# A change to a kernel

A Trainium2 kernel in raw Bass. Each change is traced through the code before it is run; then its result is given, and at the end why.

## The inputs

From the reference program:

~~~python
D_MODEL = 1024
BATCH = 1
SEQ = 512
DEPTH = 2
HEAD_DIM = 64
MLA_HEADS = 8
MLA_NOPE = 64
MLA_ROPE = 32
MLA_V = 64
MLA_Q_LORA = 384
MLA_KV_LORA = 256
ROPE_THETA = 10000.0
MOBA_HEADS = 8
MOBA_BLOCK = 256
MOBA_TOPK = 3
MOBA_QCHUNK = 32
SB_HEADS = 16
Q_BLOCK = 128
NUM_BUCKETS = 32
MAX_DISTANCE = 128
RMS_EPS = 1e-6
D_FF = -(-8 * D_MODEL // (3 * 256)) * 256
N_EVEN = (DEPTH + 1) // 2
N_ODD = DEPTH // 2
AB_IN = MLA_Q_LORA + MLA_KV_LORA + MLA_ROPE + 3 * MOBA_HEADS * HEAD_DIM
AB_OUT = MLA_HEADS * MLA_V + MOBA_HEADS * HEAD_DIM
SB_WIDTH = SB_HEADS * HEAD_DIM
kernel_name = 'hybrid_mla_moba_stickbreaking'
_drawn_inputs = setup_inputs
def setup_inputs(seed: int = 0) -> dict:
    key = jax.random.key(seed)
    ks = jax.random.split(key, 17)
    def nrm(k, shape, fan_in):
        return jax.random.normal(k, shape, jnp.float32) * (fan_in ** -0.5)
    def gain(k, shape):
        return 1.0 + 0.05 * jax.random.normal(k, shape, jnp.float32)
    return {
        'x': jax.random.normal(ks[0], (BATCH, SEQ, D_MODEL), jnp.float32),
        'mix_pre_g': gain(ks[1], (DEPTH, D_MODEL)),
        'mix_post_g': gain(ks[2], (DEPTH, D_MODEL)),
        'ffn_pre_g': gain(ks[3], (DEPTH, D_MODEL)),
        'ffn_post_g': gain(ks[4], (DEPTH, D_MODEL)),
        'ab_w_in': nrm(ks[5], (N_EVEN, D_MODEL, AB_IN), D_MODEL),
        'mla_q_norm_g': gain(ks[6], (N_EVEN, MLA_Q_LORA)),
        'mla_w_uq': nrm(ks[7], (N_EVEN, MLA_Q_LORA, MLA_HEADS * (MLA_NOPE + MLA_ROPE)), MLA_Q_LORA),
        'mla_kv_norm_g': gain(ks[8], (N_EVEN, MLA_KV_LORA)),
        'mla_w_ukv': nrm(ks[9], (N_EVEN, MLA_KV_LORA, MLA_HEADS * (MLA_NOPE + MLA_V)), MLA_KV_LORA),
        'ab_w_out': nrm(ks[10], (N_EVEN, AB_OUT, D_MODEL), AB_OUT),
        'rel_bias': 0.5 * jax.random.normal(ks[11], (NUM_BUCKETS, MOBA_HEADS), jnp.float32),
        'sb_w_qkv': nrm(ks[12], (N_ODD, D_MODEL, 3 * SB_WIDTH), D_MODEL),
        'sb_w_out': nrm(ks[13], (N_ODD, SB_WIDTH, D_MODEL), SB_WIDTH),
        'ffn_w_gate_up': nrm(ks[14], (DEPTH, D_MODEL, 2 * D_FF), D_MODEL),
        'ffn_w_down': nrm(ks[15], (DEPTH, D_FF, D_MODEL), D_FF),
    }
def setup_inputs(seed=0):
    import zlib
    import numpy as np
    out = dict(_drawn_inputs(seed))
    spreads = {}
    factors = {}
    for name, (base, spread) in spreads.items():
        noise = np.random.default_rng([zlib.crc32(name.encode()), seed]).standard_normal(out[name].shape)
        drawn = base * np.exp(spread * noise) if base else spread * noise
        out[name] = jnp.asarray(drawn.astype(out[name].dtype))
    for name, factor in factors.items():
        out[name] = (out[name] * factor).astype(out[name].dtype)
    return out
~~~

## The kernel

This version passes the check below. Parts that the changes do not touch are left out, as marked.

~~~python
import math
from contextlib import ExitStack
import numpy as np
import concourse.bass as bass
from concourse import mybir
F32 = mybir.dt.float32
F32R = mybir.dt.float32r
BF16 = mybir.dt.bfloat16
ALU = mybir.AluOpType
ACT = mybir.ActivationFunctionType
P = 128
T = 512
TT = T // P
D = 1024
KD = D // P
# ... lines 16 to 19 left out
HD = 64
ROPE = 32
QL, KVL = 384, 256
KQ, KKV = QL // P, KVL // P
MLA_QH = HD + ROPE
MLA_SCALE = float(MLA_QH) ** -0.5
SCALE = float(HD) ** -0.5
# ... lines 27 to 29 left out
MLA_PAIRS, MOBA_PAIRS, SB_PAIRS = 4, 4, 8
# ... lines 31 to 33 left out
COL_AT = {0: 0, 1: 512, 3: 896, 2: 1024}
CW = 1280
NSLOT = 3
# ... lines 37 to 43 left out
CH_SB = CH_DN0 + 3 * KD
CH_OUT1 = CH_SB + 3 * SB_PAIRS
# ... lines 46 to 53 left out
G_MIX_PRE, G_MIX_POST, G_FFN_PRE, G_FFN_POST, G_Q, G_KV, G_ROWS = 0, 16, 32, 48, 64, 67, 69
# ... lines 55 to 60 left out
def bucket_onehot():
    rel = 511 - np.arange(640)
    exact = NBUCKET // 2
    big = exact + (np.log(np.maximum(rel, exact).astype(np.float32) / np.float32(exact))
# ... lines 65 to 78 left out
def layer0_items():
    groups = []
# ... lines 81 to 90 left out
def bass_hybrid_two_layers(nc, x, mix_pre_g, mix_post_g, ffn_pre_g, ffn_post_g, ab_w_in,
# ... lines 92 to 95 left out
    bias_t = nc.dram_tensor("bias_by_distance", [8, P, 640], F32, kind="Internal")
    bias_row = nc.dram_tensor("bias_rows", [8, 640], F32, kind="Internal")
# ... lines 98 to 109 stand in the diff
        p, e = hh // 2, hh % 2
        if e:
            vt = groups[p + 1][-1] if p + 1 < len(groups) else None
            return [vt] + (groups[p + 2][0:2] if p + 2 < len(groups) else [None, None])
        if p + 1 >= len(groups):
            return [None] * 3
        g = groups[p + 1]
        return [g[2], None, g[3]] if len(g) == 5 else [g[2], None, None]
    ctx = ExitStack()
    with ctx:
        def sem(name):
# ... lines 121 to 153 stand in the diff
            oAh = sb(at0, "oA_hi", [P, 4, T], F32R)
            oAl = sb(at0, "oA_lo", [P, 4, T], F32R)
# ... lines 156 to 170 left out
            with ExitStack() as s:
                mq = [sb(s, f"mla_{n}", [P, 2, T], F32R) for n in ("q_hi", "q_lo")] \
# ... lines 173 to 180 left out
                r_kv = sb(s, "r_kv", [P, T])
# ... lines 182 to 193 left out
        with ExitStack() as s:
# ... lines 195 to 198 left out
            lsp = sb(s, "softplus", [P, 2, CW])
            nsh = sb(s, "nsp_hi", [P, 2, CW], F32R)
# ... lines 201 to 206 stand in the diff
            return ps[:, b, :]
        def banks(b):
            return ps[:, b:b + 3, :].rearrange("p b n -> p (b n)")
        SC, PT, O_BANK, P_BANK = banks(0), banks(3), 6, 7
# ... lines 211 to 213 left out
        raw_in = [sem(f"raw_in{n}") for n in range(NSLOT)]
# ... lines 215 to 217 left out
        w_hi, w_lo, w_used = sem("w_hi_done"), sem("w_lo_done"), sem("w_used")
# ... lines 219 to 239 left out
        pj_mm, pj_read, pj_hi, pj_lo = sem("proj_product"), sem("proj_bank_read"), sem("proj_hi"), sem("proj_lo")
        rp_odd = sem("rope_odd_rows")
        rp_sw, rp_cos, rp_sin, rp_done = sem("rope_swapped"), sem("rope_cos"), sem("rope_sin"), sem("rope_done")
        kr_hi, kr_lo = sem("k_rope_hi"), sem("k_rope_lo")
# ... lines 244 to 256 left out
        c_done, w_exp, sw_hi, sw_lo = sem("stick_sums"), sem("stick_exp"), sem("stick_hi"), sem("stick_lo")
        sv_done, so_hi_s, so_lo_s = sem("sb_pv_done"), sem("sb_o_hi"), sem("sb_o_lo")
        so_read = sem("sb_o_bank_read")
# ... lines 260 to 267 left out
        def load(sp, c, src, kt, cols, stride=None):
            if c.c0 >= NSLOT:
                sp.wait_ge(w_lo, c.n - NSLOT + 1)
# ... lines 271 to 284 left out
        def split_hi(act, c, also=None):
            if c.c0 >= CH_END:
                return
            if also:
                act.wait_ge(*also)
            act.wait_ge(raw_in[c.slot], 16 * (c.turn + 1))
            if c.c0 >= NSLOT:
                act.wait_ge(w_used, c.n - NSLOT + 1)
            w = width(c.c0)
            act.activation(wh[:, c.slot, 0:w], raw[:, c.slot, 0:w], ACT.Copy).then_inc(w_hi, 1)
        def split_lo(dve, c):
            if c.c0 >= CH_END:
                return
            dve.wait_ge(w_hi, c.n + 1)
            w = width(c.c0)
            dve.tensor_tensor(wl[:, c.slot, 0:w], raw[:, c.slot, 0:w], wh[:, c.slot, 0:w].bitcast(F32),
                              ALU.subtract).then_inc(w_lo, 1)
# ... lines 302 to 305 left out
        def project(pe, o, c, kt, stride, at, m, xh, xl, first=0, total=None, x_ready=None, inside=None,
                    inside_at=None):
            total = total or kt
            for k in range(kt):
# ... lines 310 to 312 left out
                last = mm3(o, wh[:, c.slot, s], wl[:, c.slot, s], xh[:, first + k, :], xl[:, first + k, :],
# ... lines 314 to 324 left out
        def stat_pe(pe, k, b, added, last=None, h=None):
# ... lines 326 to 349 left out
        def stat_dve(dve, k, b, dst, h=None):
            dve.wait_ge(st_rms, k + 1)
            nc.vector.reciprocal(rinv[:, span(h)], rms[:, span(h)]).then_inc(st_rinv, 1)
            dve.wait_ge(st_rinv, k + 1)
            if k:
                dve.wait_ge(st_bc, k)
            for t in tokens(h):
                last = nc.vector.tensor_scalar(diag[:, t, :], ident[:, :], rinv[:, t:t + 1], None, ALU.mult)
            last.then_inc(st_diag, 1)
            if dst is not None:
                stat_copy_dve(dve, k, b, dst)
        def stat_copy_dve(dve, k, b, dst):
            dve.wait_ge(st_bc, k + 1)
            nc.vector.tensor_copy(dst[:, :], bank(b)).then_inc(st_r, 1)
# ... lines 364 to 402 left out
        def f_pe(pe, chunks, fn, n, operands, f0, b):
# ... lines 404 to 407 left out
            for c, kt in chunks:
                pe.wait_ge(w_lo, c.n + 1)
                for k in range(kt):
                    s = slice(k * P, (k + 1) * P)
                    xh, xl = operands(pe, at)
                    last = mm3(bank(b), wh[:, c.slot, s], wl[:, c.slot, s], xh, xl,
# ... lines 414 to 426 left out
        def f_act_half(act, product, b, h, n, added, last=False):
# ... lines 428 to 447 left out
        OUT_BANKS = {CH_OUT0: (7, 0, 1, 2, 6), CH_OUT1: (7, 6, 0, 1, 2)}
# ... lines 449 to 451 left out
        def out_part(pe, ch, n, o_at, k0, k1):
            c = Chunk(ch + n)
            if k0 == 0:
                pe.wait_ge(w_lo, c.n + 1)
            for k in range(k0, k1):
                s = slice(k * P, (k + 1) * P)
                last = mm3(bank(OUT_BANKS[ch][n]), wh[:, c.slot, s], wl[:, c.slot, s], *o_at(k),
                           start=(k == 0), stop=(k == KD - 1))
            if k1 == KD:
                last.then_inc(w_used, 1)
# ... lines 462 to 736 left out
        def dn_sp(sp, ch, w):
            def tile(n0, i):
                for (c, kt), (k0, _) in zip(dn_chunks(ch, n0, i), DN_PARTS):
                    rows = w[k0 * P:(k0 + kt) * P, :]
# ... lines 741 to 902 left out
        ROPE_ROWS = slice(HD, HD + ROPE)
        ODD_ROPE = slice(HD - ROPE, HD)
        k_rope = logits[:, 1, 0:T]
        def rope_rows_dve(dve, x, number, scaled, rows=ROPE_ROWS):
            dve.wait_ge(*scaled)
            if number:
                dve.wait_ge(rp_done, number)
            nc.vector.stream_shuffle(rt[rows, 0, :], x[rows, :],
                                     [(j + ROPE // 2) % ROPE for j in range(ROPE)]).then_inc(rp_sw, 1)
        def rope_rows_pool(pool, x, number, scaled, rows=ROPE_ROWS):
            pool.wait_ge(*scaled)
            if number:
                pool.wait_ge(rp_done, number)
            nc.gpsimd.tensor_tensor(rt[rows, 1, :], x[rows, :], cs[rows, 0, :], ALU.mult).then_inc(rp_cos, 1)
            pool.wait_ge(rp_sw, number + 1)
            nc.gpsimd.tensor_tensor(rt[rows, 0, :], rt[rows, 0, :], cs[rows, 1, :], ALU.mult).then_inc(rp_sin, 1)
            pool.wait_ge(rp_cos, number + 1)
            pool.wait_ge(rp_sin, number + 1)
            if number == 0:
                x = k_rope
                nc.gpsimd.tensor_tensor(x[ODD_ROPE, :], rt[rows, 0, :], rt[rows, 1, :], ALU.add).then_inc(rp_odd, 1)
                pool.wait_ge(rp_odd, 1)
            nc.gpsimd.tensor_tensor(x[rows, :], rt[rows, 0, :], rt[rows, 1, :], ALU.add).then_inc(rp_done, 1)
        tiles = [tf[:, 0, :], tf[:, 1, :], diag[:, :, :].rearrange("p t n -> p (t n)")]
        def scaled_tile(it):
            return tiles[n_tf(it) % 3]
# ... lines 929 to 936 left out
        def head_of(it):
            return 2 * it[1] + it[2]
        def item_pe(pe, it):
            if it is None:
                return
            kind, p, e, c, first, last = it
            n = order[it[:3]]
            c = Chunk(c) if c is not None else None
            if n >= 7:
                pe.wait_ge(pj_read, n)
            elif n >= 5:
                pe.wait_ge(pj_read, n - 3)
            elif n == 4:
                pe.wait_ge(st_r, ST_R[N_CKV])
            if kind == "vt":
                pe.wait_ge(pj_read, n)
            if first:
                pe.wait_ge(w_lo, c.n + 1)
# ... lines 955 to 967 left out
            mm.then_inc(w_used if last else pj_mm, 1)
        split_at = {}
        for n, it in enumerate(items):
# ... lines 971 to 974 left out
        for it in items:
# ... lines 976 to 983 left out
        def qk_dst(it):
            kind, p, e = it[:3]
            if kind == "mq":
                rows = slice(0, P if e else MLA_QH)
# ... lines 988 to 994 left out
        def buffer_free(eng, it):
            kind, p, e = it[:3]
            if kind[0] == "m":
                h = head_of(it)
                if h >= 2 and kind in ("mq", "mk"):
                    eng.wait_ge(sc_done, 3 * (h - 1))
            elif kind in ("bq", "bk"):
# ... lines 1002 to 1007 stand in the diff
        def item_split_dve(dve, it):
            if it is not None and split_at[it[:3]] is not None:
                split_lo(dve, Chunk(split_at[it[:3]]))
        def item_act(act, it):
            if it is None:
                return
            kind, p, e, c, first, last = it
# ... lines 1015 to 1017 left out
            if kind == "vt":
# ... lines 1019 to 1022 left out
                a, b = v_views(vh, p % 2)
                act.activation(a, src[:, :, 0, :], ACT.Copy)
# ... lines 1025 to 1031 stand in the diff
                return
            (hi, _), rows = qk_dst(it)
# ... lines 1034 to 1040 stand in the diff
                return
            kind, p, e, c, first, last = it
            n = order[it[:3]]
            item_done(dve, it)
            if kind[0] == "m":
                rows = slice(0, MLA_QH if kind == "mq" and e == 0 else P)
                r = r_q if kind == "mq" else r_kv
                scale = MLA_SCALE if kind == "mq" else 1.0
            else:
                rows, r, scale = slice(0, P), r_pre, SCALE if kind == "bq" else 1.0
            vt_before = [i for i in items[:n] if i[0] == "vt"]
            if vt_before:
                dve.wait_ge(pj_mm, inner_order[vt_before[-1][:3]] + 1)
            for i in items[:n]:
                if i[0] != "vt" and tf_of[i[:3]] == tf_of[it[:3]] - 3 and i[:3] in lo_order:
                    dve.wait_ge(pj_lo, lo_order[i[:3]] + 1)
            nc.vector.scalar_tensor_tensor(scaled_tile(it)[rows, :], bank(item_bank(it))[rows, :], scale, r[rows, :],
                                           ALU.mult, ALU.mult).then_inc(pj_read, 1)
            if swap:
# ... lines 1060 to 1066 stand in the diff
                return
            kind, p, e, c, first, last = it
# ... lines 1069 to 1071 left out
            if kind == "vt":
                src = bank(item_bank(it)).rearrange("p (t h n) -> p t h n", t=TT, h=2)
                for x in range(2):
                    ins = nc.vector.tensor_tensor(v_views(vl, p % 2)[x], src[:, :, x, :],
                                                  v_views(vh, p % 2)[x].bitcast(F32), ALU.subtract)
                ins.then_inc(pj_read, 1)
                return
            if kind == "mk":
                for rows, b in mk_dst(p):
                    ins = nc.vector.tensor_tensor(mq[3][rows, b, :], scaled_tile(it)[rows, :],
                                                  mq[2][rows, b, :].bitcast(F32), ALU.subtract)
                ins.then_inc(pj_lo, 1)
                return
            (hi, lo), rows = qk_dst(it)
# ... lines 1086 to 1095 stand in the diff
            p, e = hh // 2, hh % 2
            pe.wait_ge(pj_lo, 1 + max(lo_order[("mk", p, 0)], lo_order[("mq", p, e)]) if p < MLA_PAIRS
                       else 1 + lo_order[("bk", p, 0)])
# ... lines 1099 to 1104 stand in the diff
                rows, b, kb, (qh, ql, kh, kl) = slice(0, P), e, k_buf(p, e), mq
            else:
                rows, b, kb, (qh, ql, kh, kl) = slice(HD * e, HD * e + HD), p % 2, p % 2, bq
            for i in (3, 1, 2, 0):
                w, at, q = P * (i + 1), ROW_AT[i], slice(i * P, (i + 1) * P)
                mm = mm3(SC[:, at:at + w], qh[rows, b, q], ql[rows, b, q], kh[rows, kb, 0:w], kl[rows, kb, 0:w],
                         start=(i != 0), stop=True)
                if i != 2:
                    mm.then_inc(sc_done, 1)
        def scores_dve(dve, hh):
# ... lines 1115 to 1126 left out
            for x, i in enumerate((3, 1, 2, 0)):
# ... lines 1128 to 1130 left out
                ins = nc.vector.tensor_tensor_reduce(logits[:, b, at:at + w], SC[:, at:at + w], add[:, T - w:T], 1.0,
                                                     -3.0e38, ALU.add, ALU.max, mx[:, b, i:i + 1])
            ins.then_inc(sc_read, 1)
            dve.wait_ge(sc_read, hh + 1)
            nc.vector.tensor_scalar(nmx[:, b, :], mx[:, b, :], -1.0, None, ALU.mult).then_inc(mx_neg, 1)
        def exp_act(act, hh):
            b = hh % 2
            act.wait_ge(mx_neg, hh + 1)
            for i in (3, 1, 2, 0):
                w, at = P * (i + 1), ROW_AT[i]
                ins = act.activation(logits[:, b, at:at + w], logits[:, b, at:at + w], ACT.Exp,
                                     bias=nmx[:, b, i:i + 1], accum_out=den[:, b, i:i + 1])
            ins.then_inc(e_done, 1)
        def den_dve(dve, hh):
            dve.wait_ge(e_done, hh + 1)
            nc.vector.reciprocal(rden[:, hh % 2, :], den[:, hh % 2, :]).then_inc(den_inv, 1)
        def norm_act(act, hh):
            b = hh % 2
            act.wait_ge(den_inv, hh + 1)
            for i in (3, 1, 2, 0):
                w, at = P * (i + 1), ROW_AT[i]
                ins = act.activation(logits[:, b, at:at + w], logits[:, b, at:at + w], ACT.Copy,
                                     scale=rden[:, b, i:i + 1])
            ins.then_inc(p_done, 1)
# ... lines 1155 to 1161 stand in the diff
                for i in range(j, TT):
                    mm = nc.tensor.transpose(PT[:, COL_AT[j] + (i - j) * P:COL_AT[j] + (i - j + 1) * P],
                                             logits[:, hh % 2, ROW_AT[i] + j * P:ROW_AT[i] + (j + 1) * P], ident[:, :])
# ... lines 1165 to 1179 left out
            return mm
        def pv_pe(pe, hh):
# ... lines 1182 to 1188 stand in the diff
        def out0_at(k):
            return oh[k], ol[k]
        def o_act(act, p):
            act.wait_ge(pv_done, 2 * p + 2)
            act.activation(oh[p], bank(O_BANK), ACT.Copy).then_inc(o_hi, 1)
# ... lines 1194 to 1200 stand in the diff
            return c
        def sb_bank(p, j):
            return {(0, 0): 6, (0, 1): 7, (0, 2): 5, (1, 0): 4, (1, 1): 3}.get((p, j), P_BANK) \
                if isinstance(p, int) else P_BANK
# ... lines 1205 to 1209 left out
        def early(p):
            return isinstance(p, int) and p <= 1
        def sb_read(p, j):
            if isinstance(p, int) and p == 0:
                return (1, 2, 3, 6)[j]
            if early(p) and j < 2:
                return (4, 5)[j]
            if isinstance(p, int) and p == SB_PAIRS - 1 and j == 3:
                return 4 * p + 4
            return 4 * p + (0, 2, 3, 5)[j]
# ... lines 1220 to 1225 left out
        def sb_project(pe, p, j, inside=None, inside_at=None):
            if not (early(p) and j < 2):
                pe.wait_ge(qj_read, (sb_read(p - 1, 2), sb_read(p, 0), 5 if early(p)
                                     else sb_read(p, 1))[j])
            c = sb_chunk(p, j)
            pe.wait_ge(w_lo, c.n + 1)
            project(pe, bank(sb_bank(p, j)), c, KD, P, 0, P, uh, ul, inside=inside, inside_at=inside_at)\
                .then_inc(w_used, 1)
        def sb_vt_pe(pe, p, par):
            pe.wait_ge(qj_read, sb_read(p, 2))
            if not early(p):
                pe.wait_ge(so_read, 2 * p - 2)
            elif p == 1:
                pe.wait_ge(qj_read, sb_read(0, 3))
# ... lines 1240 to 1243 left out
        def sb_q_act(act, p, par):
            act.wait_ge(qj_read, sb_read(p, 0))
            if not early(p):
                act.wait_ge(z_done, 2 * p - 2)
            act.activation(sq[0][:, par, :], sb_tile(p, 0), ACT.Copy).then_inc(qj_hi, 1)
        def sb_k_act(act, p, par):
            act.wait_ge(qj_read, sb_read(p, 1))
            if not early(p):
                act.wait_ge(z_done, 2 * p - 2)
            act.activation(sq[2][:, par, :], sb_tile(p, 1), ACT.Copy).then_inc(qj_hi, 1)
# ... lines 1254 to 1256 left out
        def sb_v_act(act, p, par):
# ... lines 1258 to 1261 left out
            for e in range(2):
                ins = act.activation(v_part(par, e, 0), src[:, :, e, :], ACT.Copy)
            ins.then_inc(qj_hi, 1)
        def sb_scale(dve, p, j):
            dve.wait_ge(w_used, sb_chunk(p, j).n + 1)
            if isinstance(p, int) and (p == 0 or (p == 1 and j < 2)):
                if (p, j) == (0, 2):
                    dve.wait_ge(qj_lo, 2)
            else:
                dve.wait_ge(qj_mm, p if j == 2 else p - 1)
                dve.wait_ge(qj_lo, (2 * p, 2 * p + 1, 2 * p + 1)[j])
            nc.vector.scalar_tensor_tensor(sb_tile(p, j), bank(sb_bank(p, j)), -SCALE if j == 0 else 1.0,
                                           r_pre[:, :], ALU.mult, ALU.mult).then_inc(qj_read, 1)
# ... lines 1275 to 1282 left out
        def sb_v_dve(dve, p, par):
            dve.wait_ge(qj_hi, sb_hi(p, 3))
            src = bank(O_BANK).rearrange("p (t h n) -> p t h n", t=TT, h=2)
            for e in range(2):
                ins = nc.vector.tensor_tensor(v_part(par, e, 1), src[:, :, e, :], v_part(par, e, 0).bitcast(F32),
                                              ALU.subtract)
            ins.then_inc(qj_read, 1)
        def z_block(par, e, j, lhs, rhs, start):
            rows, at = slice(HD * e, HD * e + HD), COL_AT[j]
# ... lines 1292 to 1317 left out
        def z_act_exp(act, p, e):
            hh = p * 2 + e
            act.wait_ge(z_done, hh + 1)
            if not (isinstance(p, int) and p == 0):
                act.wait_ge(sw_lo, hh - 1)
# ... lines 1323 to 1334 left out
        def ns_dve_hi(dve, p, e):
            hh = p * 2 + e
            dve.wait_ge(ns_f, hh + 1)
            if not (isinstance(p, int) and p == 0):
                dve.wait_ge(c_done, hh - 1)
            nc.vector.tensor_copy(nsh[:, e, :], lsp[:, e, :]).then_inc(ns_hi, 1)
# ... lines 1341 to 1359 left out
        def w_dve(dve, p, e):
            dve.wait_ge(w_exp, p * 2 + e + 1)
            if not (isinstance(p, int) and p == 0):
                dve.wait_ge(sv_done, 2 * p - 1 + e)
            nc.vector.tensor_copy(swh[:, e, :], lsp[:, e, :]).then_inc(sw_hi, 1)
        def stick_lo(eng, op, p, e):
# ... lines 1366 to 1372 stand in the diff
                pe.wait_ge(so_read, p * 2 + 1)
            for j in range(TT):
                w, at = T - P * j, COL_AT[j]
                for n, x in enumerate((swh, swl)):
                    mm = nc.tensor.matmul(bank(b)[:, P * j:T], sv[:, par, e, j, :], x[:, e, at:at + w],
                                          start=(j == 0 and n == 0), stop=(j == TT - 1 and n == 1),
                                          skip_group_check=True)
            mm.then_inc(sv_done, 1)
# ... lines 1381 to 1384 left out
        def sb_o_act(act, p, e, b):
            act.wait_ge(sv_done, p * 2 + e + 1)
            act.activation(so_at(soh, p, e), bank(b)[head_rows(e), :], ACT.Copy)
            if not (isinstance(p, int) and p == 0):
                act.wait_ge(so_lo_s, p * 2 + e - 1)
            act.activation(sqt[head_rows(e), :], bank(b)[head_rows(1 - e), :], ACT.Copy).then_inc(so_hi_s, 1)
        def sb_o_read(dve, p, e, b):
            dve.wait_ge(so_hi_s, p * 2 + e + 1)
            if not (isinstance(p, int) and p == 0):
                dve.wait_ge(so_lo_s, p * 2 + e - 1)
            nc.vector.tensor_tensor(acc[head_rows(e), :], bank(b)[head_rows(e), :], so_at(soh, p, e).bitcast(F32),
                                    ALU.subtract).then_inc(so_read, 1)
        def sb_o_dve(dve, p, e):
            dve.wait_ge(so_read, p * 2 + e + 1)
            nc.vector.tensor_tensor(so_at(sol, p, e), acc[head_rows(e), :], sqt[head_rows(e), :], ALU.add)\
                .then_inc(so_lo_s, 1)
        def out1_at(k):
            return soh[:, k, :], sol[:, k, :]
        def sb_pair_pe(pe, p, par, first=False, q_next=True, last=False):
            q = 1 - par
            if not first:
# ... lines 1406 to 1452 stand in the diff
            w_act(act, p, 0)
            w_act(act, p, 1)
            if not last:
                sb_v_act(act, p + 1, q)
                if q_next:
# ... lines 1458 to 1502 stand in the diff
            with eng.Fori(0, (SB_PAIRS - 4) // 2) as i:
                pair(eng, i * 2 + 2, 0)
                pair(eng, i * 2 + 3, 1)
            pair(eng, SB_PAIRS - 2, 0, q_next=False)
# ... lines 1507 to 1509 left out
        def _(sp):
# ... lines 1511 to 1526 left out
            for rows in (ROPE_ROWS, ODD_ROPE):
                sp.dma_start(cs[rows, :, :], rope_d.rearrange("a r t -> r a t")).then_inc(tables_in, 16)
            for p in range(MLA_PAIRS):
                c = Chunk(CH_MLA + 2 * p)
                sp.wait_ge(w_lo, c.n - NSLOT + 1)
# ... lines 1532 to 1537 left out
                sp.wait_ge(w_lo, c.n - NSLOT + 1)
# ... lines 1539 to 1564 left out
        def _(pool):
            nc.gpsimd.memset(ones[:, :], 1.0).then_inc(tri_ready, 1)
            pool.wait_ge(tri_ready, 1)
            nc.gpsimd.memset(eps_t[:, :], EPS).then_inc(tri_ready, 1)
# ... lines 1569 to 1596 left out
            pool.wait_ge(sq_added, AD0[N_CKV + 1])
# ... lines 1598 to 1630 left out
        def _(act):
# ... lines 1632 to 1636 left out
            for k in range(KD):
                act.wait_ge(h_ready, k + 1)
                act.activation(uh[:, k, :], hT[:, k, :], ACT.Copy, scale=gains[:, k:k + 1]).then_inc(uh_ready, 1)
                if k in (1, KD - 1):
                    split_hi(act, Chunk(1 if k == 1 else 2))
            for t in range(TT):
# ... lines 1643 to 1645 left out
                act.activation(junk[:, :], xt[:, t, :], ACT.Square, accum_out=ssx[:, t:t + 1]).then_inc(ssx_ready, 1)
# ... lines 1647 to 1652 left out
            act.activation(big[:, :], tri_f[:, :], ACT.Copy, scale=-NEG).then_inc(tri_r_ready, 1)
# ... lines 1654 to 1656 left out
            for n in range(len(IN_TILES)):
# ... lines 1658 to 1662 left out
                k, first = lat_norm[n]
# ... lines 1664 to 1668 left out
                act.activation(hi[:, m, :], tf[:, n % 2, :], ACT.Copy,
                               scale=gains[:, lat_gain[n]:lat_gain[n] + 1]).then_inc(lat_hi, 1)
# ... lines 1671 to 1676 stand in the diff
                rows = ODD_ROPE if b else ROPE_ROWS
# ... lines 1678 to 1691 stand in the diff
                    item_act(act, it)
                if hh % 2:
                    item_act(act, a)
# ... lines 1695 to 1701 left out
                if hh + 2 < NH0:
                    exp_act(act, hh + 2)
                if hh % 2 == 0:
                    item_act(act, a)
# ... lines 1706 to 1712 stand in the diff
                    o_act(act, hh // 2)
            def out_last_half(ch, k):
# ... lines 1715 to 1740 left out
        def _(dve):
            split_lo(dve, Chunk(0))
            dve.wait_ge(x_tr, 1)
            nc.vector.tensor_copy(hT[:, 0, :], bank(0)).then_inc(h_ready, 1)
            dve.wait_ge(gains_tr, 1)
            nc.vector.tensor_copy(gains[:, :], bank(7)[:, 0:G_ROWS]).then_inc(gains_ready, 1)
            dve.wait_ge(gains_ready, 1)
            for k in range(KD + 1):
                if 0 < k < KD:
                    dve.wait_ge(x_tr, k + 1)
                    nc.vector.tensor_copy(hT[:, k, :], bank(k)).then_inc(h_ready, 1)
# ... lines 1752 to 1768 left out
            for n in range(len(IN_TILES)):
# ... lines 1770 to 1774 left out
                rows = slice(0, P) if n < 5 else ROPE_ROWS
# ... lines 1776 to 1781 left out
                if n < 5:
# ... lines 1783 to 1786 left out
                    nc.vector.scalar_tensor_tensor(lo[:, m, :], tf[:, n % 2, :],
                                                   gains[:, lat_gain[n]:lat_gain[n] + 1],
                                                   hi[:, m, :].bitcast(F32), ALU.mult, ALU.subtract)\
                        .then_inc(lat_ready, 1)
            dve.wait_ge(tables_in, 32)
# ... lines 1792 to 1828 stand in the diff
                    den_dve(dve, hh + 1)
                probs_dve(dve, hh)
                if hh % 2:
                    item_split_dve(dve, a)
                else:
# ... lines 1834 to 1840 stand in the diff
                item_scale(dve, c)
                if hh % 2 == 0:
                    item_lo(dve, a)
# ... lines 1844 to 1850 stand in the diff
            out_dve(dve, CH_OUT0)
            res_dve(dve, 0, 0, N_POST_A0, G_MIX_POST, G_FFN_PRE, CH_GU0)
# ... lines 1853 to 1882 left out
        def _(pe):
# ... lines 1884 to 1891 left out
            nc.tensor.transpose(bank(7)[:, 0:G_ROWS], graw[:, :], ident[0:G_ROWS, 0:G_ROWS]).then_inc(gains_tr, 1)
# ... lines 1893 to 1902 left out
            for n in range(2, len(IN_TILES)):
                cols = IN_TILES[n][1]
                c = Chunk(CH_IN + n)
                pe.wait_ge(w_lo, c.n + 1)
                project(pe, bank(n)[0:cols, :], c, KD, P, 0, cols, uh, ul).then_inc(w_used, 1)
# ... lines 1908 to 1915 left out
            item_pe(pe, items[0])
            pe.wait_ge(st_r, ST_R[N_CQ])
            stat_pe(pe, N_CKV, 6, (sq_added, AD0[N_CKV + 1]))
# ... lines 1919 to 1930 stand in the diff
                item_pe(pe, a)
                if hh + 2 < NH0:
                    scores_pe(pe, hh + 2)
                item_pe(pe, b)
                if hh == NH0 - 3:
                    pe.wait_ge(pj_read, len(items))
# ... lines 1937 to 1956 left out
            sb_project(pe, 1, 1, lambda: spread_pe(pe, N_SB, 0), 0)
            pe.wait_ge(st_r, ST_R[N_SB])
            z_first(pe, 0)
            sb_vt_pe(pe, 0, 0)
# ... lines 1961 to 1966 stand in the diff
            last_pe(pe)
_INS = ['x', 'mix_pre_g', 'mix_post_g', 'ffn_pre_g', 'ffn_post_g', 'ab_w_in', 'mla_q_norm_g', 'mla_w_uq',
        'mla_kv_norm_g', 'mla_w_ukv', 'ab_w_out', 'rel_bias', 'sb_w_qkv', 'sb_w_out', 'ffn_w_gate_up', 'ffn_w_down']
# ... lines 1970 to 1988 left out
~~~

## The check

Each version is built for the chip and then run in the instruction-level simulator with its race detector on. The run must end, and the outputs must be finite and agree with the reference within bounds. A version can fail by a data race, a semaphore race, a deadlock, NaN or inf, wrong values, a read of memory that it has not written, or a refusal by the build. The simulator fills memory that was never written with NaN and refuses most reads of bytes that still belong to an earlier tile.

## Change 1, to the kernel above

~~~diff
--- before.py
+++ after.py
@@ -98,12 +98,14 @@
     groups = layer0_items()
     items = [it for g in groups for it in g]
     order = {it[:3]: n for n, it in enumerate(items)}
+    read_at = {it[:3]: n + 1 for n, it in enumerate(items[0:4] + items[5:7] + [items[4]] + items[7:])}
+    vector_items = [it for g in groups for it in ([g[1], g[0]] + g[2:] if g[0][0] == "mq" else g)]
     split_order = {}
-    for it in items:
+    for it in vector_items:
         if it[0] not in ("mv", "bv"):
             split_order[it[:3]] = len(split_order)
     inner_order = {}
-    for it in items:
+    for it in items[0:4] + [items[5], items[4]] + items[6:]:
         if not it[5]:
             inner_order[it[:3]] = len(inner_order)
     def slots_of_step(hh):
@@ -121,33 +123,6 @@
             return ctx.enter_context(nc.semaphore(name))
         def sb(stack, name, shape, dt=F32):
             return stack.enter_context(nc.sbuf_tensor(name, shape, dt))
-        hT = sb(ctx, "residual", [P, KD, T])
-        with ExitStack() as s:
-            h_tok = sb(s, "h_tokens", [P, KD, T])
-        uh = sb(ctx, "u_hi", [P, KD, T], F32R)
-        with ExitStack() as s:
-            F = sb(s, "block_out", [P, KD, T])
-        ul = sb(ctx, "u_lo", [P, KD, T], F32R)
-        raw = sb(ctx, "w_raw", [P, NSLOT, 1024])
-        wh = sb(ctx, "w_hi", [P, NSLOT, 1024], F32R)
-        wl = sb(ctx, "w_lo", [P, NSLOT, 1024], F32R)
-        ident = sb(ctx, "ident", [P, P])
-        ones = sb(ctx, "ones", [P, P])
-        tri_f = sb(ctx, "tri_f", [P, P])
-        negtri = sb(ctx, "negtri", [P, P], F32R)
-        negones = sb(ctx, "negones", [P, P], F32R)
-        identb = sb(ctx, "identb", [P, P], BF16)
-        big = sb(ctx, "big", [P, P], BF16)
-        gains = sb(ctx, "gains", [P, G_ROWS])
-        r_pre = sb(ctx, "r_pre", [P, T])
-        acc = sb(ctx, "sq_sum", [P, T])
-        sqt = sb(ctx, "sq_tile", [P, T])
-        diag = sb(ctx, "diag", [P, TT, P])
-        tf = sb(ctx, "tf", [P, 2, T])
-        rms = sb(ctx, "rms", [P, TT])
-        rinv = sb(ctx, "rinv", [P, TT])
-        ssx = sb(ctx, "ssx", [P, TT])
-        eps_t = sb(ctx, "eps", [P, 1])
         with ExitStack() as at0:
             vh = sb(at0, "v_hi", [P, 2, TT, 192], F32R)
             vl = sb(at0, "v_lo", [P, 2, TT, 192], F32R)
@@ -201,6 +176,34 @@
             nsl = sb(s, "nsp_lo", [P, 2, CW], F32R)
             swh = sb(s, "stick_hi", [P, 2, CW], F32R)
             swl = sb(s, "stick_lo", [P, 2, CW], F32R)
+        sb(ctx, "stage_buffers", [P, 27680])
+        hT = sb(ctx, "residual", [P, KD, T])
+        with ExitStack() as s:
+            h_tok = sb(s, "h_tokens", [P, KD, T])
+        uh = sb(ctx, "u_hi", [P, KD, T], F32R)
+        with ExitStack() as s:
+            F = sb(s, "block_out", [P, KD, T])
+        ul = sb(ctx, "u_lo", [P, KD, T], F32R)
+        raw = sb(ctx, "w_raw", [P, NSLOT, 1024])
+        wh = sb(ctx, "w_hi", [P, NSLOT, 1024], F32R)
+        wl = sb(ctx, "w_lo", [P, NSLOT, 1024], F32R)
+        ident = sb(ctx, "ident", [P, P])
+        ones = sb(ctx, "ones", [P, P])
+        tri_f = sb(ctx, "tri_f", [P, P])
+        negtri = sb(ctx, "negtri", [P, P], F32R)
+        negones = sb(ctx, "negones", [P, P], F32R)
+        identb = sb(ctx, "identb", [P, P], BF16)
+        big = sb(ctx, "big", [P, P], BF16)
+        gains = sb(ctx, "gains", [P, G_ROWS])
+        r_pre = sb(ctx, "r_pre", [P, T])
+        acc = sb(ctx, "sq_sum", [P, T])
+        sqt = sb(ctx, "sq_tile", [P, T])
+        diag = sb(ctx, "diag", [P, TT, P])
+        tf = sb(ctx, "tf", [P, 2, T])
+        rms = sb(ctx, "rms", [P, TT])
+        rinv = sb(ctx, "rinv", [P, TT])
+        ssx = sb(ctx, "ssx", [P, TT])
+        eps_t = sb(ctx, "eps", [P, 1])
         ps = ctx.enter_context(nc.psum_tensor("banks", [P, 8, T], F32))
         brow = logits[0:8, 0, 0:640]
         def bank(b):
@@ -1002,6 +1005,8 @@
                 eng.wait_ge(sc_done, 3 * 2 * max(p - 1, MLA_PAIRS))
             if kind == "vt" and p >= 2:
                 eng.wait_ge(pv_done, 2 * (p - 1))
+        def keys_first(b, c):
+            return (c, b) if b is not None and b[0] == "mq" else (b, c)
         def item_split_act(act, it):
             if it is not None and split_at[it[:3]] is not None:
                 split_hi(act, Chunk(split_at[it[:3]]), ukv(split_at[it[:3]]))
@@ -1025,7 +1030,7 @@
                 act.activation(b, src[:, :, 1, :], ACT.Copy).then_inc(pj_hi, 1)
                 return
             if kind == "mk":
-                act.wait_ge(pj_read, order[it[:3]] + 1)
+                act.wait_ge(pj_read, read_at[it[:3]])
                 for rows, b in mk_dst(p):
                     ins = act.activation(mq[2][rows, b, :], scaled_tile(it)[rows, :], ACT.Copy)
                 ins.then_inc(pj_hi, 1)
@@ -1034,7 +1039,7 @@
             if kind == "mq":
                 act.wait_ge(rp_done, head_of(it) + 2)
             else:
-                act.wait_ge(pj_read, order[it[:3]] + 1)
+                act.wait_ge(pj_read, read_at[it[:3]])
             act.activation(hi, scaled_tile(it)[rows, :], ACT.Copy).then_inc(pj_hi, 1)
         def item_scale(dve, it, swap=True):
             if it is None or it[0] == "vt":
@@ -1060,7 +1065,7 @@
                 item_swap(dve, it)
         def item_swap(dve, it):
             if it[0] == "mq":
-                rope_rows_dve(dve, scaled_tile(it), head_of(it) + 1, (pj_read, order[it[:3]] + 1),
+                rope_rows_dve(dve, scaled_tile(it), head_of(it) + 1, (pj_read, read_at[it[:3]]),
                               ODD_ROPE if it[2] else ROPE_ROWS)
         def item_lo(dve, it):
             if it is None:
@@ -1086,10 +1091,10 @@
             nc.vector.tensor_tensor(lo, scaled_tile(it)[rows, :], hi.bitcast(F32), ALU.subtract).then_inc(pj_lo, 1)
         def item_pool(pool, it):
             if it is not None and it[0] == "mq":
-                rope_rows_pool(pool, scaled_tile(it), head_of(it) + 1, (pj_read, order[it[:3]] + 1),
+                rope_rows_pool(pool, scaled_tile(it), head_of(it) + 1, (pj_read, read_at[it[:3]]),
                                ODD_ROPE if it[2] else ROPE_ROWS)
         lo_order = {}
-        for it in items:
+        for it in vector_items:
             if it[0] in ("mq", "mk", "bq", "bk"):
                 lo_order[it[:3]] = len(lo_order)
         def scores_pe(pe, hh):
@@ -1099,6 +1104,8 @@
             if hh == 0:
                 pe.wait_ge(kr_lo, 1)
                 pe.wait_ge(pad_ready, 6)
+            if hh == 3:
+                pe.wait_ge(kr_lo, 2)
             if hh:
                 pe.wait_ge(sc_read, hh)
             if p < MLA_PAIRS:
@@ -1155,7 +1162,7 @@
         def probs_pe(pe, hh):
             pe.wait_ge(p_done, hh + 1)
             if hh == 0:
-                pe.wait_ge(pj_read, 7)
+                pe.wait_ge(pj_read, read_at[items[6][:3]])
             if hh:
                 pe.wait_ge(pt_lo, hh)
             for j in range(TT):
@@ -1182,7 +1189,7 @@
             p, e = hh // 2, hh % 2
             pe.wait_ge(pt_lo, hh + 1)
             if e == 0:
-                pe.wait_ge(pj_read, order[("vt", p, 0)] + 1)
+                pe.wait_ge(pj_read, read_at[("vt", p, 0)])
                 if p:
                     pe.wait_ge(o_lo, p)
             values(bank(O_BANK), (vh, vl), p % 2, e, pth, ptl, 0).then_inc(pv_done, 1)
@@ -1194,7 +1201,7 @@
         def o_dve(dve, p):
             dve.wait_ge(o_hi, p + 1)
             nc.vector.tensor_tensor(ol[p], bank(O_BANK), oh[p].bitcast(F32), ALU.subtract).then_inc(o_lo, 1)
-        LAST_O_BANKS = (3, 4)
+        LAST_O_BANKS = (4, 3)
         def sb_chunk(p, j):
             c = Chunk(CH_SB + j)
             c.turn, c.n = c.turn + p, c.n + p * 3
@@ -1366,7 +1373,7 @@
             eng.wait_ge(sw_hi, p * 2 + e + 1)
             op(swl[:, e, :], lsp[:, e, :], swh[:, e, :].bitcast(F32), ALU.subtract).then_inc(sw_lo, 1)
         def sb_pv_pe(pe, p, par, e, b, v_read):
-            pe.wait_ge(sw_lo, 2 * SB_PAIRS if isinstance(p, int) and p == SB_PAIRS - 1 else p * 2 + e + 1)
+            pe.wait_ge(sw_lo, p * 2 + e + 1)
             if e == 0:
                 pe.wait_ge(qj_read, v_read)
             elif b == O_BANK:
@@ -1406,47 +1413,55 @@
                 sb_pv_pe(pe, p - 1, q, 0, O_BANK, sb_read(p, 3))
             if last:
                 pe.wait_ge(so_lo_s, 2 * p - 2)
-                out_part(pe, CH_OUT1, 0, out1_at, 3, 5)
+                out_part(pe, CH_OUT1, 0, out1_at, 3, 6)
             elif not first:
                 sb_project(pe, p + 1, 1)
             if not first:
                 sb_pv_pe(pe, p - 1, q, 1, O_BANK, None)
             if last:
-                out_part(pe, CH_OUT1, 0, out1_at, 5, 6)
-                pe.wait_ge(so_lo_s, 2 * p)
-                out_part(pe, CH_OUT1, 1, out1_at, 0, 7)
+                pe.wait_ge(so_read, 2 * p)
+                out_part(pe, CH_OUT1, 1, out1_at, 0, 6)
             else:
                 sb_project(pe, p + 1, 2)
             c_pe(pe, p, 0)
+            if first:
+                sb_project(pe, p + 2, 0)
             c_pe(pe, p, 1)
             if last:
+                pe.wait_ge(so_lo_s, 2 * p)
                 pe.wait_ge(w_exp, 2 * SB_PAIRS - 1)
-                out_part(pe, CH_OUT1, 2, out1_at, 0, 5)
-                for e in range(2):
-                    sb_pv_pe(pe, p, par, e, LAST_O_BANKS[e], sb_read(p, 3))
+                out_part(pe, CH_OUT1, 2, out1_at, 0, 3)
+                sb_pv_pe(pe, p, par, 0, LAST_O_BANKS[0], sb_read(p, 3))
+                out_part(pe, CH_OUT1, 2, out1_at, 3, 6)
+                sb_pv_pe(pe, p, par, 1, LAST_O_BANKS[1], None)
                 return
             sb_vt_pe(pe, p + 1, q)
             if q_next:
-                sb_project(pe, p + 2, 0)
+                if not first:
+                    sb_project(pe, p + 2, 0)
             else:
                 pe.wait_ge(so_lo_s, 6)
                 out_part(pe, CH_OUT1, 0, out1_at, 0, 3)
             z_pair_pe(pe, p + 1, q)
         def sb_pair_act(act, p, par, first=False, q_next=True, last=False):
             q = 1 - par
-            if not first:
+            if first:
+                split_hi(act, sb_chunk(p + 2, 0))
+            else:
                 z_act_exp(act, p, 0)
                 sb_o_act(act, p - 1, 0, O_BANK)
             z_act_exp(act, p, 1)
             if not first:
                 z_act_ln(act, p, 0)
+            if last:
+                sb_o_act(act, p - 1, 1, O_BANK)
             z_act_ln(act, p, 1)
             if not last:
-                split_hi(act, sb_chunk(p + 2, 0))
                 if not first:
+                    split_hi(act, sb_chunk(p + 2, 0))
                     sb_k_act(act, p + 1, q)
                 split_hi(act, sb_chunk(p + 2, 1))
-            if not first:
+            if not (first or last):
                 sb_o_act(act, p - 1, 1, O_BANK)
             if not last:
                 split_hi(act, sb_chunk(p + 2, 2))
@@ -1458,45 +1473,54 @@
                     sb_q_act(act, p + 2, par)
         def sb_pair_dve(dve, p, par, first=False, q_next=True, last=False):
             q = 1 - par
-            if not first:
+            if first:
+                split_lo(dve, sb_chunk(p + 2, 0))
+            else:
                 z_dve_clamp(dve, p, 0)
                 sb_o_read(dve, p - 1, 0, O_BANK)
             z_dve_clamp(dve, p, 1)
             if not first:
                 sb_o_dve(dve, p - 1, 0)
                 z_dve(dve, p, 0)
-                ns_dve_hi(dve, p, 0)
+                if last:
+                    sb_o_read(dve, p - 1, 1, O_BANK)
                 if not last:
                     sb_scale(dve, p + 1, 1)
+                ns_dve_hi(dve, p, 0)
                 ns_dve_lo(dve, p, 0)
             z_dve(dve, p, 1)
             ns_dve_hi(dve, p, 1)
             if not (first or last):
                 sb_k_dve(dve, p + 1, q)
-            if not first:
+            if not (first or last):
                 sb_o_read(dve, p - 1, 1, O_BANK)
             ns_dve_lo(dve, p, 1)
             if not first:
                 sb_o_dve(dve, p - 1, 1)
             if not last:
-                split_lo(dve, sb_chunk(p + 2, 0))
+                if not first:
+                    split_lo(dve, sb_chunk(p + 2, 0))
                 sb_scale(dve, p + 1, 2)
                 split_lo(dve, sb_chunk(p + 2, 1))
                 split_lo(dve, sb_chunk(p + 2, 2))
+            if first:
+                sb_scale(dve, p + 2, 0)
             w_dve(dve, p, 0)
+            if last:
+                stick_lo(dve, nc.vector.tensor_tensor, p, 0)
             w_dve(dve, p, 1)
             if last:
                 stick_lo(dve, nc.vector.tensor_tensor, p, 1)
             else:
-                if q_next:
+                if q_next and not first:
                     sb_scale(dve, p + 2, 0)
                 sb_v_dve(dve, p + 1, q)
                 if q_next:
                     sb_q_dve(dve, p + 2, par)
         def sb_pair_pool(pool, p, par, first=False, q_next=True, last=False):
-            stick_lo(pool, nc.gpsimd.tensor_tensor, p, 0)
             if not last:
-                stick_lo(pool, nc.gpsimd.tensor_tensor, p, 1)
+                for e in range(2):
+                    stick_lo(pool, nc.gpsimd.tensor_tensor, p, e)
         def sb_turns(eng, pair):
             pair(eng, 0, 0, first=True)
             pair(eng, 1, 1)
@@ -1671,6 +1695,7 @@
                 square(act, tf[:, n % 2, :], first, k)
             act.wait_ge(brow_out, 16)
             act.dma_start(bias_t.ap(), bias_row.ap().unsqueeze(1).to_broadcast([8, P, 640])).then_inc(skew_out, 16)
+            item_split_act(act, items[0])
             stat_act(act, N_CKV, 6, KVL)
             act.wait_ge(rp_done, 1)
             for b in range(3):
@@ -1678,14 +1703,16 @@
                 ins = act.activation(mq[2][rows, b, :], k_rope[rows, :], ACT.Copy)
             ins.then_inc(kr_hi, 1)
             load_functions(act, EXP_SET)
-            for n, it in enumerate(items[0:5]):
-                item_act(act, it)
-                item_split_act(act, it)
-                if n == 2:
-                    exp_act(act, 0)
+            item_act(act, items[1])
+            item_act(act, items[0])
+            item_split_act(act, items[3])
+            item_act(act, items[2])
+            exp_act(act, 0)
             norm_act(act, 0)
+            item_act(act, items[4])
+            item_split_act(act, items[4])
             exp_act(act, 1)
-            before = items[5:7]
+            before = keys_first(*items[5:7])
             for hh in range(NH0):
                 a, b, c = slots_of_step(hh)
                 for it in before:
@@ -1706,7 +1733,7 @@
                     item_act(act, b)
                 item_split_act(act, b)
                 item_split_act(act, c)
-                before = (b, c) if hh % 2 else ()
+                before = keys_first(b, c) if hh % 2 else ()
                 if hh == NH0 - 2:
                     split_hi(act, Chunk(CH_OUT0 + AHEAD))
                 if hh % 2:
@@ -1792,37 +1819,43 @@
             rope_rows_dve(dve, tf[:, 1, :], 0, (in_scaled, 6))
             stat_copy_dve(dve, N_CQ, 6, r_q)
             dve.wait_ge(st_r, 2)
+            item_split_dve(dve, items[0])
             item_scale(dve, items[0], False)
-            stat_dve(dve, N_CKV, 6, r_kv)
+            stat_dve(dve, N_CKV, 6, None)
+            item_swap(dve, items[0])
+            stat_copy_dve(dve, N_CKV, 6, r_kv)
             dve.wait_ge(st_r, 3)
-            item_swap(dve, items[0])
             dve.wait_ge(rp_cos, 1)
             item_scale(dve, items[1])
+            def rope_lo(b):
+                rows = ODD_ROPE if b else ROPE_ROWS
+                return nc.vector.tensor_tensor(mq[3][rows, b, :], k_rope[rows, :], mq[2][rows, b, :].bitcast(F32),
+                                               ALU.subtract)
             dve.wait_ge(kr_hi, 1)
-            for b in range(3):
-                rows = ODD_ROPE if b else ROPE_ROWS
-                ins = nc.vector.tensor_tensor(mq[3][rows, b, :], k_rope[rows, :], mq[2][rows, b, :].bitcast(F32),
-                                              ALU.subtract)
-            ins.then_inc(kr_lo, 1)
-            for n in (0, 2, 4):
-                if n == 2:
-                    for it in items[2:4]:
-                        item_scale(dve, it)
-                    scores_dve(dve, 0)
-                for it in items[n:min(n + 2, 5)]:
-                    item_lo(dve, it)
-                if n == 4:
-                    den_dve(dve, 0)
-                for it in items[n:min(n + 2, 5)]:
-                    item_split_dve(dve, it)
-            scores_dve(dve, 1)
+            rope_lo(0)
+            rope_lo(1).then_inc(kr_lo, 1)
+            item_scale(dve, items[2])
+            item_lo(dve, items[1])
+            item_lo(dve, items[0])
+            item_scale(dve, items[3])
+            rope_lo(2).then_inc(kr_lo, 1)
+            item_split_dve(dve, items[3])
+            item_lo(dve, items[2])
+            scores_dve(dve, 0)
             for it in items[5:7]:
                 item_scale(dve, it)
-            before = items[5:7]
+            den_dve(dve, 0)
+            item_lo(dve, items[4])
+            item_split_dve(dve, items[4])
+            scores_dve(dve, 1)
+            before = keys_first(*items[5:7])
             for hh in range(NH0):
                 a, b, c = slots_of_step(hh)
                 for it in before:
                     item_lo(dve, it)
+                early = hh % 2 == 0 and a is not None and a[0] == "mq"
+                if early:
+                    item_scale(dve, a)
                 if hh % 2:
                     item_lo(dve, a)
                 if hh + 1 < NH0:
@@ -1834,7 +1867,8 @@
                     if hh:
                         o_dve(dve, hh // 2 - 1)
                     item_split_dve(dve, a)
-                    item_scale(dve, a)
+                    if not early:
+                        item_scale(dve, a)
                 if hh + 2 < NH0:
                     scores_dve(dve, hh + 2)
                 item_scale(dve, b)
@@ -1844,7 +1878,7 @@
                     item_lo(dve, b)
                 item_split_dve(dve, b)
                 item_split_dve(dve, c)
-                before = (b, c) if hh % 2 else ()
+                before = keys_first(b, c) if hh % 2 else ()
                 if hh == NH0 - 2:
                     split_lo(dve, Chunk(CH_OUT0 + AHEAD))
             o_dve(dve, NH0 // 2 - 1)
@@ -1919,12 +1953,12 @@
             pe.wait_ge(lat_ready, 5)
             item_pe(pe, items[1])
             spread_pe(pe, N_CKV, 6)
-            for n in range(2, 7):
+            for n in (2, 3, 5):
                 item_pe(pe, items[n])
-                if n == 3:
-                    scores_pe(pe, 0)
-                if n == 4:
-                    scores_pe(pe, 1)
+            scores_pe(pe, 0)
+            item_pe(pe, items[4])
+            item_pe(pe, items[6])
+            scores_pe(pe, 1)
             for hh in range(NH0):
                 a, b, c = slots_of_step(hh)
                 probs_pe(pe, hh)
@@ -1961,6 +1995,7 @@
             z_first(pe, 1)
             sb_turns(pe, sb_pair_pe)
             out_part(pe, CH_OUT1, 0, out1_at, 6, 7)
+            out_part(pe, CH_OUT1, 1, out1_at, 6, 7)
             out_part(pe, CH_OUT1, 2, out1_at, 5, 7)
             out_pe(pe, CH_OUT1, 2, 2, N_POST_A1, out1_at, (so_lo_s, 2 * SB_PAIRS), (7, 7, 7))
             gu_pe(pe, CH_GU1, 1, N_FFN1)
~~~

### Trace

1. Hunks in order.
 - `read_at`, `vector_items`, `inner_order`: new numbering for `pj_read`, `pj_hi`/`pj_lo` and `pj_mm`.
 - SBUF: long-lived tensors move behind `stage_buffers` [P, 27680].
 - `keys_first`; item helpers and `pv_pe`/`probs_pe` wait by `read_at`.
 - `scores_pe`: `kr_lo` ≥ 2 at hh 3.
 - `LAST_O_BANKS` becomes (4, 3); `sb_pv_pe` always waits `sw_lo` ≥ 2p+e+1.
 - `sb_pair_*`: first and last turns reordered; `out_part` ranges over CH_OUT1 tiles 0, 1, 2 altered.
 - ACT, DVE and PE preludes for items 0 to 6 reordered; `kr_lo` split in two.
 - PE tail: one `out_part` line added after `sb_turns`.

2. Space. `stage_buffers` is 27680·4 = 110720 bytes. `hT`, `uh`, `ul`: 3·16384 = 49152. `raw`, `wh`, `wl`: 3·12288 = 36864. Five fp32 [P,P] tensors: 2560. `identb`, `big`: 512. `gains`: 276. `r_pre`, `acc`, `sqt`: 6144. `diag` 2048, `tf` 4096, small ones 52. The sum is 212424 of about 212992 bytes; rounding small tensors to 32 bytes adds 88. It fits. `h_tok` still overlays `uh`, and `F` overlays `ul`. Whether every stage stays within 110720 bytes depends on allocations left out.

3. `pj_read` numbering. Does the vector queue increment in `read_at` order? `item_scale` runs for items 0, 1, 2, 3, giving 1 to 4. Then `for it in items[5:7]` gives 5 and 6, and `item_lo(dve, items[4])`, the "vt" branch, gives 7. That is exactly `items[0:4] + items[5:7] + [items[4]]`.

4. `pj_mm` numbering. PE issues items 0, 1, 2, 3, 5, then 4, then 6. `inner_order` walks `items[0:4] + [items[5], items[4]] + items[6:]`, skipping items with it[5]. It agrees. Could scaling item 5 block on the transpose of item 4? Item 4 on PE needs `pj_read` ≥ 4, which the scale of item 3 supplies, and item 5 on PE needs `pj_read` ≥ 2. No cycle appears.

5. Keys first. `vector_items` places g[1] ("mk") before g[0] ("mq"). ACT issues `item_act(act, items[1])` then `items[0]`; DVE issues `item_lo` in the same order. In the loop, `keys_first(b, c)` swaps both engines alike, so `lo_order` still describes the increments.

6. `kr_lo`. `rope_lo(0)` and `rope_lo(1)` precede the first increment; `rope_lo(2)` carries the second. Only buffer 2 could be read too early. The body of `k_buf` is left out, so which head first reads buffer 2 cannot be read off; the wait at hh 3 is consistent with alternating odd buffers.

7. First turn. `sb_project(pe, p + 2, 0)` moves between the two `c_pe` calls. Its weights come from `split_hi`/`split_lo` of chunk (2, 0), now at the start of the ACT and DVE turns. DVE issues `sb_scale(dve, p + 2, 0)` before `w_dve(p, 0)`; it waits for that projection's `w_used`, and PE reaches the projection without needing `w_dve`. That order is not circular.

8. Last turn, banks. O_BANK is 6, and `OUT_BANKS[CH_OUT1]` is (7, 6, 0, 1, 2). Tile 1 writes bank 6 after `pe.wait_ge(so_read, 2 * p)`. With p = 7 that is 14, the increment of `sb_o_read(6, 1)`, which itself waited on ACT's `so_hi_s`. Bank 6 is free by then. Tile 1 reads k 0 to 5, covered by the earlier `so_lo_s` ≥ 12.

9. Last turn, P·V. Does the e = 0 product into bank 4 have to follow head 1's weights? The old wait was `2 * SB_PAIRS` = 16; the new one is 15 for e = 0. DVE now issues `stick_lo(p, 0)` before `w_dve(p, 1)`, so `sw_lo` = 15 does not imply `w_exp` = 16. If head 1's sums lie in banks 3 to 5, as the early projections in 3, 4, 5 before `z_first` suggest, ACT's read of bank 4 is unordered with the PE write. The Trainium skill's PSUM page says TensorE writing and ScalarE reading one bank and quadrant together is an error. The bodies of `c_pe` and `w_act` are left out, so this stays an open but serious suspicion.

10. Last turn, accumulation ranges. Tile 0: turn p−1 (`q_next=False`) does `0, 3`; the last turn does `3, 6`; the tail does `6, 7`. Each k from 0 to 6 is met once. Tile 1: `0, 6`, then the added `6, 7`: once each. Tile 2: `out_part(pe, CH_OUT1, 2, out1_at, 0, 3)` covers k 0, 1, 2; `3, 6` covers 3, 4, 5; then the unchanged tail line `out_part(pe, CH_OUT1, 2, out1_at, 5, 7)` covers 5 and 6. So k = 5 is issued twice.

11. Can the second k = 5 be harmless? `out_part` passes `start=(k == 0)` and `stop=(k == KD - 1)`, so at k = 5 both are false. By the same skill page, a matmul that does not start a group adds where the written bit is set, and k = 0 to 4 have set the bits in bank 0. Nothing between clears bank 0: the intervening P·V products go to banks 4 and 3, and tiles 0 and 1 to banks 7 and 6. The product for soh/sol block 5 therefore enters twice.

12. Size. Tile 2 is 128 of the 1024 output features for all 512 tokens. Of its eight equal contraction blocks one is doubled, an error of about sqrt(1/8), near 35 % of that tile's typical value. The layer-1 post norm rescales but does not remove it, and the residual and FFN carry it to the output. The values stay finite.

13. Weighing. The double count in step 10 is met on every schedule and rests mostly on printed lines. The bank 4 overlap of step 9 would be reported sooner if it is real, but its deciding lines are left out. The numbering, key order and `kr_lo` changes hold where visible. The forecast is wrong finite values from the doubled k = 5 term, with a data race on bank 4 as the nearest alternative.

Verdict before the run: it gives wrong values (chance of passing: 3 in 100).

### Result

The version failed with a data race.

~~~text
PsumBankConflict: PSUM bank conflict (core 0): PE WRITE(banks) and the earlier Activation READ(banks) both use PSUM bank 4, partitions 0-31, and nothing orders them: the earlier instruction is Activation instruction #622 and engine PE is only synchronized with Activation instructions through #621.
Prior Instruction I-2209 : ACT Activation wait:S[stick_sums]>=16 out=[dt.float32@softplus_set+1280:[[2560, 128], [1, 1280]]] in=[dt.float32@banks_set+1536:[[4096, 128], [1, 1280]], 0, -1, 0] func=ActivationFunctionType.Exp  update:S[stick_exp]++1
Current Instruction I-8334 :  PE Matmult wait:S[sb_bank_read]>=32 out=[dt.float32@banks_set+2048:[[4096, 128], [1, 512]]] in=[dt.float32r@stick_hi_set:[[2560, 128], [1, 512]], dt.float32r@sb_v_set+1024:[[2048, 128], [1, 128]]] start_tensor_calc=True stop_tensor_calc=False tile_size=(128, 128) tile_position=(0, 0) 
~~~

## Trying a fix

Step 9 found it: Activation #622, the Exp behind `stick_sums` ≥ 16, reads from bank 3 on across bank 4, where I-8334 starts P·V; `sw_lo` ≥ 15 does not order them. PE must wait `w_exp` ≥ 16. Step 10's doubled k = 5 is mended too.

~~~diff
--- before.py
+++ after.py
@@ -1432,4 +1432,5 @@
                 pe.wait_ge(w_exp, 2 * SB_PAIRS - 1)
                 out_part(pe, CH_OUT1, 2, out1_at, 0, 3)
+                pe.wait_ge(w_exp, 2 * SB_PAIRS)
                 sb_pv_pe(pe, p, par, 0, LAST_O_BANKS[0], sb_read(p, 3))
                 out_part(pe, CH_OUT1, 2, out1_at, 3, 6)
@@ -1997,5 +1998,5 @@
             out_part(pe, CH_OUT1, 0, out1_at, 6, 7)
             out_part(pe, CH_OUT1, 1, out1_at, 6, 7)
-            out_part(pe, CH_OUT1, 2, out1_at, 5, 7)
+            out_part(pe, CH_OUT1, 2, out1_at, 6, 7)
             out_pe(pe, CH_OUT1, 2, 2, N_POST_A1, out1_at, (so_lo_s, 2 * SB_PAIRS), (7, 7, 7))
             gu_pe(pe, CH_GU1, 1, N_FFN1)
~~~

The wait counts the increment of Activation #622 itself, so bank 4 is free, and the first P·V still need not await head 1's split. PE has already issued both `c_pe` calls, so no cycle shows. Head 1's P·V in bank 3 is covered by `sw_lo` ≥ 16. Tile 2 now runs 0–3, 3–6, 6–7, leaving k = 7 to `out_pe`. The left-out tail, and values not yet compared, are the remaining risk. Chance of passing: 87 in 100.

The patched version passed the check.

The run confirms that `w_exp` ≥ 16 orders the bank 4 product and that no cycle arises; the patched version was not run on a chip. This cures the fault, giving up the overlap of head 0's product with head 1's exponential. Restoring `2 * SB_PAIRS` in `sb_pv_pe` would also order it, but later. The 6, 7 hunk was not tested alone; "leaving k = 7 to `out_pe`" guesses at a left-out body.

## Why change 1 failed

The rule, from the Trainium skill's PSUM page and from the message, is that two engines may not use one bank and quadrant unordered. Before the change, `sw_lo` ≥ 16 implied `w_exp` = 16, so banks 3 and 4 were free. The change put `stick_lo(dve, nc.vector.tensor_tensor, p, 0)` ahead of `w_dve(p, 1)` and shortened the wait to 15.

The second fault, the repeated k = 5, has its own rule: a matmul that does not start a group adds where the written bit is set, so each block may be issued once.

On a chip an overlap is `PSUM_COLLISION` with wrong data, and an early write would also replace sums not yet read. How often that happens there is not run.

The trace in hindsight. Step 13 went wrong. Step 9 had the exact pair, bank 4 and the missing `w_exp` = 16, but was ranked below step 10 because "its deciding lines are left out".

Printed lines carried it further. `SC, PT, O_BANK, P_BANK = banks(0), banks(3), 6, 7` with `CW = 1280` leaves two three-bank regions. The wait for `w_exp` 15 stands right before `out_part` writes tile 2 into bank 0, which points to head 0's sums in the first. Head 1's therefore likely lie in banks 3 to 5, and the message settles it: the Exp reads 1280 columns from offset 1536, which is the start of bank 3. The removed `2 * SB_PAIRS` guarded products into banks 3 and 4.

Steps 10 and 11 stand: k = 5 of tile 2 is issued twice, a second fault that `out_part(pe, CH_OUT1, 2, out1_at, 6, 7)` removes in the patched version. Its effect, and so the size in step 12, is not run, since the bank conflict comes first. Step 7 checked only `w_used` for the moved `sb_scale` and passed over its `qj_mm` and `qj_lo` waits; the patched version keeps that move and passes.

To carry over. When a change weakens a semaphore wait, list every PSUM bank and quadrant that the released instruction uses, and check that the remaining waits still order it after the other engines' earlier reads and writes there. A conflict that stops the run is reported ahead of any wrong sum, because the outputs can be compared only when the run ends.
